# A change to a kernel

A Trainium2 kernel in Tile for eight cores. Each change is traced through the code before it is run; then its result is given, and at the end why.

## The inputs

From the reference program:

~~~python
D_MODEL = 1024
BATCH = 1
SEQ = 512
DEPTH = 2
N_MIXERS = 2
HEAD_DIM = 64
N_MIX_HEADS = 12
N_MEM_HEADS = 4
MEM_LEN = 256
D_MIX = N_MIX_HEADS * HEAD_DIM
D_MEM = N_MEM_HEADS * HEAD_DIM
D_CAT = D_MIX + D_MEM
D_FF = -(-8 * D_MODEL // (3 * 256)) * 256
N_REL_BUCKETS = 32
REL_MAX_EXACT = 16
REL_MAX_DIST = 2048
Q_BLOCK = 128
NSA_KV_HEADS = 2
NSA_GROUP = N_MIX_HEADS // NSA_KV_HEADS
CMP_LEN = 32
CMP_STRIDE = 16
CMP_HIDDEN = 256
SEL_BLOCK = 64
N_SEL = 16
WINDOW = 512
N_BRANCH = 3
FORCE_BONUS = 1e4
NSA_IN = D_MIX + 6 * NSA_KV_HEADS * HEAD_DIM + N_MIX_HEADS * N_BRANCH + D_MEM
Q_LORA = 256
KV_LORA = 128
IDX_HEADS = 8
IDX_DIM = 64
DSA_TOPK = 256
DSA_IN = Q_LORA + KV_LORA + IDX_DIM + IDX_HEADS + D_MEM
N_NSA_LAYERS = (DEPTH + 1) // 2
N_DSA_LAYERS = DEPTH // 2
NEG = -1e30
EPS = 1e-6
kernel_name = 'hybrid_nsa_dsa_memory_trunk'
~~~

The reference program's inputs, by name, type and shape, before any split over the cores:

~~~text
x: bfloat16 [1, 512, 1024]
mem: bfloat16 [1, 256, 1024]
rel_bias: bfloat16 [32, 12]
norm_mix: bfloat16 [2, 1024]
norm_ffn: bfloat16 [2, 1024]
norm_mem: bfloat16 [2, 1024]
w_mem_kv: bfloat16 [2, 1024, 512]
w_out: bfloat16 [2, 1024, 1024]
ffn_gate: bfloat16 [2, 1024, 2816]
ffn_up: bfloat16 [2, 1024, 2816]
ffn_down: bfloat16 [2, 2816, 1024]
nsa_w_in: bfloat16 [1, 1024, 1828]
nsa_gate_b: bfloat16 [1, 36]
nsa_cmp_pos_k: bfloat16 [1, 32, 64]
nsa_cmp_pos_v: bfloat16 [1, 32, 64]
nsa_cmp_k_w1: bfloat16 [1, 2048, 256]
nsa_cmp_k_b1: bfloat16 [1, 256]
nsa_cmp_k_w2: bfloat16 [1, 256, 64]
nsa_cmp_k_b2: bfloat16 [1, 64]
nsa_cmp_v_w1: bfloat16 [1, 2048, 256]
nsa_cmp_v_b1: bfloat16 [1, 256]
nsa_cmp_v_w2: bfloat16 [1, 256, 64]
nsa_cmp_v_b2: bfloat16 [1, 64]
dsa_w_in: bfloat16 [1, 1024, 712]
dsa_q_norm: bfloat16 [1, 256]
dsa_kv_norm: bfloat16 [1, 128]
dsa_w_q_up: bfloat16 [1, 256, 768]
dsa_w_uk: bfloat16 [1, 128, 12, 64]
dsa_w_uv: bfloat16 [1, 128, 12, 64]
dsa_w_q_idx: bfloat16 [1, 256, 512]
dsa_kidx_norm: bfloat16 [1, 64]
norm_final: bfloat16 [1024]
~~~

## The kernel

This version passes the check below. Parts that the changes do not touch are left out, as marked.

~~~python
import math
import ml_dtypes
import numpy as np
import concourse.bass as bass
from concourse import mybir
F32 = mybir.dt.float32
I32 = mybir.dt.int32
F32R = mybir.dt.float32r
BF = mybir.dt.bfloat16
H16 = mybir.dt.float16
AF = mybir.ActivationFunctionType
ALU = mybir.AluOpType
# ... lines 13 to 17 left out
PITCH = 1280
# ... lines 19 to 49 left out
def kernel(tc, ins, outs):
# ... lines 51 to 56 left out
    scr = nc.dram_tensor("bias_scratch", [13, PITCH], BF, kind="Internal")
    import contextlib
    es = contextlib.ExitStack()
    with es:
# ... lines 61 to 63 left out
        def S(name, shape, dt=H16, tag=None):
            return sb.tile(shape, dt, name=name, tag=tag or name)
        def W(tag, shape, dt=H16, bufs=2):
            return wk.tile(shape, dt, name=tag, tag=tag, bufs=bufs)
        def WA(nm, shape, dt=H16):
            return wk.tile(shape, dt, name=nm, tag="WA", bufs=3)
        def WB(nm, shape, dt=H16):
# ... lines 71 to 73 left out
        def PS_():
            return P("S", 3)
# ... lines 76 to 79 left out
        def PM():
            return P("M", 1)
        es.enter_context(tc.manual_schedule())
        pid = nc.sync.partition_id()
        def after(load, ins):
            tc.add_manual_dep(load.ins, ins.ins.name, mybir.DependencyInfo(mybir.DependencyClass.Sync, mybir.DependencyReason.DATA), reason="pace loads")
# ... lines 86 to 98 left out
        for n, nm in enumerate(("norm_mix", "norm_mem", "norm_ffn", "norm_final")):
# ... lines 100 to 103 left out
        def load_norm(eng, n, nm):
            src = ins[nm].rearrange("l (k p) -> (l k) p", p=128) if n < 3 else ins[nm].rearrange("(k p) -> k p", p=128)
            eng.dma_start(out=rows[16 * n:16 * n + src.shape[0], :], in_=src)
        cst = S("cst", [128, 1056], BF)
        xo = S("xo", [64, 1024], BF)
        win = sb.tile([128, 8, 1828], BF, name="win", tag="win")
        wsrc = ins["nsa_w_in"][0].rearrange("(k p) n -> p k n", p=128)
        early = sb.tile([128, 8192], BF, name="early", tag="yrecv")
        memx = early[:, 0:2048].rearrange("p (b d) -> p b d", b=2)
# ... lines 113 to 115 left out
        gb = S("gb", [64, 36], BF)
        tie = S("tie", [64, 512], F32)
        B = S("B", [128, 2, 3, 512], BF)
        cm = S("cm", [64, 256], BF)
        pool.memset(B[:, 0, :, 256:512], NEG)
        nc.scalar.dma_start(out=cst[:], in_=cdram[:, :])
        load_norm(nc.scalar, 0, "norm_mix")
        load_norm(nc.scalar, 1, "norm_mem")
# ... lines 124 to 130 stand in the diff
        q.dma_start(out=w2[0:32, 0:64], in_=ins["nsa_cmp_k_w2"][0])
        q.dma_start(out=w2[32:64, 64:128], in_=ins["nsa_cmp_v_w2"][0])
        q.dma_start(out=rows2[36:37, 0:64], in_=ins["nsa_cmp_k_b2"][0:1, :])
        q.dma_start(out=rows2[36:37, 64:128], in_=ins["nsa_cmp_v_b2"][0:1, :])
        q.dma_start(out=rows2[37:38, 0:32], in_=ins["nsa_cmp_k_b1"][0:1, :])
        q.dma_start(out=rows2[37:38, 32:64], in_=ins["nsa_cmp_v_b1"][0:1, :])
# ... lines 137 to 158 stand in the diff
            load_norm(nc.sync, 3, "norm_final")
            nc.sync.dma_start(out=tie[32:64, :], in_=tdram[:, :])
            nc.sync.dma_start(out=cm[:], in_=bass.AP(scr, 12 * PITCH + 255, [[256, 2], [-1, 32], [1, 256]]))
        def load_wout(l):
            t = sb.tile([128, 8, 1024], BF, name="wout%d" % l, tag="wout")
            src = ins["w_out"][l].rearrange("(k p) n -> p k n", p=128)
            def piece(a):
                return lambda: nc.sync.dma_start(out=t[:, 2 * a:2 * a + 2, :], in_=src[:, 2 * a:2 * a + 2, :])
            return t, [piece(a) for a in range(4)]
        def load_ffn(l):
# ... lines 169 to 171 left out
            return (g, u, d), [
                lambda: nc.sync.dma_start(out=g[:], in_=ins["ffn_gate"][l].rearrange("(k p) n -> p k n", p=128)),
                lambda: nc.sync.dma_start(out=u[:], in_=ins["ffn_up"][l].rearrange("(k p) n -> p k n", p=128)),
                lambda: nc.sync.dma_start(out=d[:, 0:2, :], in_=ins["ffn_down"][l, 0:256, :].rearrange("(k p) n -> p k n", p=128)),
                lambda: nc.sync.dma_start(out=d[0:96, 2, :], in_=ins["ffn_down"][l, 256:352, :]),
# ... lines 177 to 181 left out
        ident = cst[:, 0:128]
# ... lines 183 to 187 left out
        sel = [cst[0:96, 128 + 128 * s:256 + 128 * s] for s in range(3)]
        rsel = cst[:, 512:544]
# ... lines 190 to 201 left out
        def warm(n, bank=PM, src=None):
            p = bank()
            for _ in range(n):
                pe.matmul(p[:], lhsT=(src or cst)[:, 0:128], rhs=(src or cst)[:, 0:512], start=True, stop=True)
        def exchange(dst, src, **kw):
            with tc.collective(replica_groups=GROUPS, shared_outs=[dst], sems=1) as cc:
                inc = cc.remote_dma_broadcast_einops(dst, src, remote_sem=cc.sems[0], **kw)
                cc.wait_inc(cc.sems[0], inc, acquire=[dst])
        def exchanges(parts):
            with tc.collective(replica_groups=GROUPS, shared_outs=[p[0] for p in parts], sems=len(parts)) as cc:
                incs = []
                for n, (dst, src, kw, produce) in enumerate(parts):
                    produce()
                    incs.append(cc.remote_dma_broadcast_einops(dst, src, remote_sem=cc.sems[n], **kw))
                for n, (dst, src, kw, produce) in enumerate(parts):
                    cc.wait_inc(cc.sems[n], incs[n], acquire=[dst])
        def bc(ap2, n):
            return ap2.unsqueeze(2).to_broadcast([ap2.shape[0], ap2.shape[1], n])
        def newton_steps(y, v):
            n = y.shape[-1]
            parts = y.shape[0]
            c = -0.703952253
            a = W("nw_a", [128, 128], F32, bufs=3)[0:parts, 0:n]
            dve.tensor_scalar(y.bitcast(I32), v.bitcast(I32), -0.5, float(0x5F1FFFF9), op0=ALU.mult, op1=ALU.add)
# ... lines 226 to 230 left out
            dve.scalar_tensor_tensor(y, in0=a, scalar=-2.38924456, in1=y, op0=ALU.add, op1=ALU.mult)
            yield
            dve.tensor_tensor(a, y, y, op=ALU.mult)
            yield
            dve.scalar_tensor_tensor(a, in0=a, scalar=-0.5 * c ** 3, in1=v, op0=ALU.mult, op1=ALU.mult)
            yield
            dve.scalar_tensor_tensor(y, in0=a, scalar=1.5 * c, in1=y, op0=ALU.add, op1=ALU.mult)
# ... lines 238 to 250 stand in the diff
                        if next(f[1], fillers) is fillers:
                            fillers.remove(f)
                rnd += 1
        def rstd_of(ss_ap, n, dim, parts=128):
            t = W("rs_t", [128, 64], F32)
            dve.tensor_scalar(t[0:parts, 0:n], ss_ap, 1.0 / dim, EPS, op0=ALU.mult, op1=ALU.add)
# ... lines 257 to 259 left out
        def norm_begin(gkey, bank):
            return {"g": nidx[gkey], "sq": WA("sq", [128, 8, 64], F32R), "hg": WB("hg", [128, 8, 64], F32), "p": bank()}
        def norm_part(nm, h_sb, c0, c1):
            act.activation(nm["sq"][:, c0:c1], h_sb[:, c0:c1], AF.Square)
            pool.tensor_tensor(nm["hg"][:, c0:c1], h_sb[:, c0:c1], bc(vecs[:, nm["g"] + c0:nm["g"] + c1], 64), op=ALU.mult)
            for k in range(c0, c1):
                pe.matmul(nm["p"][:, 0:64], lhsT=ones_r[:], rhs=nm["sq"][:, k, :], start=(k == 0), stop=(k == 7))
        def norm_rstd(nm):
            r = rstd_of(nm["p"][:, 0:64], 64, 1024)
            return lambda n: r[:].unsqueeze(1).to_broadcast([128, n, 64])
        def split(src, hi, lo, scale=1.0):
            act.mul(hi, src, scale)
            if len(src.shape) == 4:
                for h in range(src.shape[1]):
                    dve.scalar_tensor_tensor(lo[:, h], in0=src[:, h], scalar=scale, in1=hi[:, h], op0=ALU.mult, op1=ALU.subtract)
            else:
                dve.scalar_tensor_tensor(lo, in0=src, scalar=scale, in1=hi, op0=ALU.mult, op1=ALU.subtract)
# ... lines 277 to 280 left out
        rk = rmem[:, :, 0:256].bitcast(H16)
        rv0 = rmem[:, :, 256:384]
        rv1 = rmem[:, :, 384:448].bitcast(H16)
        def mem_stats():
            ss = W0["ss"] = W("mss", [128, 2], F32)
            junk = early[:, 7168:8192]
            for b in range(2):
                act.activation(junk, memx[:, b, :], AF.Square, accum_out=ss[:, b:b + 1])
        def g_mem_scale():
            ss = W0["ss"]
            t = W("mrs_t", [128, 2], F32)
            dve.tensor_scalar(t[:], ss[:], 1.0 / 1024, EPS, op0=ALU.mult, op1=ALU.add)
            yield
            r = W("mrs_r", [128, 2], F32)
            yield from newton_steps(r[:], t[:])
            yield
            rb = W("mrb", [128, 2, 128], F32, bufs=1)
            for b in range(2):
                dve.tensor_scalar(rb[:, b], ones_f[:], r[:, b:b + 1], None, op0=ALU.mult)
            yield
            pr = PF()
            for b in range(2):
                pe.matmul(pr[:, 128 * b:128 * b + 128], lhsT=rb[:, b], rhs=idf[:], start=True, stop=True)
            yield
            rT = W("mrT", [64, 256], F32, bufs=1)
            act.copy(rT[:], pr[0:64, 0:256])
            W0["r"], W0["rT"] = r, rT
        def g_mem_T():
            wg32 = early[:, 5120:7168].bitcast(F32).rearrange("p (l k n) -> p l k n", l=2, k=8)
            wgh = W0["wgh"] = W("wgh", [128, 2, 8, 64], H16, bufs=1)
            wgl = W0["wgl"] = W("wgl", [128, 8, 64], H16, bufs=1)
            for b in range(2):
                for k4 in range(2):
                    p = PF()
                    for k in range(4):
                        kk = 4 * k4 + k
                        pe.matmul(p[:, 128 * k:128 * k + 128], lhsT=memx[:, b, 128 * kk:128 * kk + 128], rhs=ident, start=True, stop=True)
                    yield
                    (act.copy if k4 else dve.tensor_copy)(memT[:, 4 * k4:4 * k4 + 4, 128 * b:128 * b + 128], p[:].rearrange("p (k m) -> p k m", k=4))
                    yield
                l = b
                o = nidx[("norm_mem", l)]
                pool.tensor_tensor(wg32[:, l], wmem[:, l], bc(vecs[:, o:o + 8], 64), op=ALU.mult)
                yield
                act.copy(wgh[:, l], wg32[:, l])
                if l == 0:
                    pool.tensor_tensor(wgl[:], wg32[:, 0], wgh[:, 0], op=ALU.subtract)
                yield
        def g_memory():
            snd = W("msnd", [128, 448], F32, bufs=1)
            sk = snd[:, 0:256].bitcast(H16).rearrange("p (l m) -> p l m", l=2)
            sv0 = snd[:, 256:384].rearrange("p (b d) -> p b d", b=2)
            sv1 = snd[:, 384:448].bitcast(H16).rearrange("p (b d) -> p b d", b=2)
            pool.memset(sk[64:128, 1, :], 0.0)
            wgh, wgl, r, rT = W0["wgh"], W0["wgl"], W0["r"], W0["rT"]
            for l in range(2):
                ws = [wgh[:, l], wgl[:]][0:2 - l]
                n = 8 * len(ws)
                p = PF()
                i = 0
                for w in ws:
                    for k in range(8):
                        pe.matmul(p[0:64, 0:256], lhsT=w[:, k, :], rhs=memT[:, k, :], start=(i == 0), stop=(i == n - 1))
                        i += 1
                    yield
                if l == 0:
                    k32 = W("k32", [64, 256], F32, bufs=1)
                    dve.tensor_tensor(k32[:], p[0:64, 0:256], rT[0:64, :], op=ALU.mult)
                    yield
                    act.copy(sk[0:64, 0, :], k32[:])
                    yield
                    dve.tensor_tensor(sk[64:128, 0, :], k32[:], sk[0:64, 0, :], op=ALU.subtract)
                else:
                    dve.tensor_tensor(sk[0:64, 1, :], p[0:64, 0:256], rT[0:64, :], op=ALU.mult)
                p = PF()
                for b in range(2):
                    i = 0
                    for w in ws:
                        for k in range(8):
                            pe.matmul(p[:, 64 * b:64 * b + 64], lhsT=memT[:, k, 128 * b:128 * b + 128], rhs=w[:, k, :], start=(i == 0), stop=(i == n - 1))
                            i += 1
                    yield
                sv = sv0 if l == 0 else sv1
                dve.tensor_tensor(sv, p[:, 0:128].rearrange("p (b d) -> p b d", b=2), bc(r[:, 0:2], 64), op=ALU.mult)
                yield
            exchange(rmem[:], snd[:], repeat="R p f -> S p R f")
            W0["mem"] = True
# ... lines 368 to 374 left out
        def mem_attend(l, qm, OT, rk, rv):
            p = PF()
            for hm in range(4):
                st = 64 * (hm % 2)
                t = hm // 2
                pe.matmul(p[st:st + 64, 256 * t:256 * t + 256], lhsT=qm[:, hm, :], rhs=rk[0:64, hm, 256:512], start=True, stop=True)
# ... lines 381 to 384 left out
            Pm = WB("mP", [128, 2, 256], H16)
# ... lines 386 to 389 left out
            ds = []
            for t in range(2):
                d = W("diag", [128, 128], H16, bufs=4)
                dve.tensor_scalar(d[:], id16[:], rc[:, t:t + 1], None, op0=ALU.mult)
                ds.append(d)
            yield
            pt = PT()
            for t in range(2):
                for b in range(2):
                    d = ds[t]
                    pe.matmul(pt[:, 128 * (2 * t + b):128 * (2 * t + b) + 128], lhsT=Pm[:, t, 128 * b:128 * b + 128], rhs=d[:], start=True, stop=True)
            PT16 = WB("mPT", [128, 2, 2, 128], H16)
            act.copy(PT16[:], pt[:].rearrange("p (t b r) -> p t b r", t=2, b=2))
            po = PM()
            for hm in range(4):
                st = 64 * (hm % 2)
                t = hm // 2
# ... lines 407 to 425 stand in the diff
        ffn_gates = []
        YP = ((0, 4), (4, 6), (6, 8))
        def ffn(l, hT, wts, nm):
            wg, wu, wd = wts
            np_ = 2 if l == 0 else 1
            hs = [W("hn", [128, 8, 64], H16) for _ in range(np_)]
            ev = sb.tile([128, 8192], H16, name="ev%d" % l, tag="ev")
            warm(17 - 3 * l)
            rb = norm_rstd(nm)
            hg = nm["hg"]
            def hi(kh):
                cs = slice(4 * kh, 4 * kh + 4)
                return lambda: dve.tensor_tensor(hs[0][:, cs], hg[:, cs], rb(4), op=ALU.mult)
            def lo():
                dve.tensor_tensor(hg[:], hg[:], rb(8), op=ALU.mult)
                dve.tensor_tensor(hs[1][:], hg[:], hs[0][:], op=ALU.subtract)
# ... lines 442 to 444 left out
            if l == 0:
                evl = ev[:, 4096:8192].rearrange("p (r k i) -> p r k i", r=8, k=8)
                parts.append((evl.rearrange("p r k i -> p r (k i)"), hs[1][:].rearrange("p k i -> p (k i)"), ag, lo))
            exchanges(parts)
            srcs = [[evp[0][:, :, k, :] for k in range(4)], [evp[1][:, :, k, :] for k in range(4)]]
            if l == 0:
                srcs.append([evl[:, :, k, :] for k in range(8)])
            acts = [sb.tile([128, 3, 512], H16, name="act%d_%d" % (l, i), tag="actT%d" % i) for i in range(np_)]
            ms = [128, 128, 96]
            pgs = [[PS_(), PS_()], [PS_(), PF()], [PT(), PT()]]
            for i, src in enumerate(srcs):
                for t in range(3):
                    m = ms[t]
                    for w, p in ((wg, pgs[t][0]), (wu, pgs[t][1])):
                        for kk, x in enumerate(src):
                            k = 4 * i + kk if i < 2 else kk
                            mm = pe.matmul(p[0:m, :], lhsT=w[:, k, 128 * t:128 * t + m], rhs=x, start=(i == 0 and kk == 0), stop=(i == len(srcs) - 1 and k == 7))
                            if i == len(srcs) - 1 and t == 0 and kk == 0 and w is wg:
                                ffn_gates.append(mm)
            for t in range(3):
# ... lines 465 to 468 left out
                gs = WB("gs", [128, 512], F32)
# ... lines 470 to 494 left out
            def down(n):
                a0, b0 = YP[n]
                def go():
                    dps = [f() for f in banks[n]]
                    for tt in ((0, 1), (2,)):
                        for c in range(b0 - a0):
                            cc = a0 + c
# ... lines 502 to 506 left out
                            if t == 2:
                                src = p[:].rearrange("p (r i) -> p r i", r=8)
# ... lines 509 to 530 left out
        warm(4, src=wtile)
# ... lines 532 to 538 left out
        hT = S("hT", [128, 8, 64], F32)
# ... lines 540 to 550 left out
        dve.tensor_tensor(xl[:], hg[:], xn[:], op=ALU.subtract)
        warm(2)
# ... lines 553 to 555 left out
        warm(6)
        rs0 = rstd_of(p2[:, 0:64], 64, 1024)
        def rbc(n):
            return rs0[:].unsqueeze(1).to_broadcast([128, n, 64])
        def proj(p_ap, c0, m):
            i = 0
            for xx in (xn, xl):
                for k in range(8):
                    last = pe.matmul(p_ap, lhsT=win[:, k, c0:c0 + m], rhs=xx[:, k, :], start=(i == 0), stop=(i == 15))
                    i += 1
            return last
        snd = W("snd", [128, 384], F32, bufs=1)
        kvs = snd[:, 0:256].bitcast(H16).rearrange("p (n i) -> p n i", n=8)
        pack = sb.tile([128, 4096], F32, name="pack", tag="ev")
        pk8 = pack[:, 0:3072].rearrange("p (r f) -> p r f", r=8)
        kvr = pk8[:, :, 0:256].bitcast(H16).rearrange("p r (n i) -> p r n i", n=8)
# ... lines 572 to 578 stand in the diff
            lastv = proj(pv[:, 64 * br:64 * br + 64], 1152 + 256 * br, 128)
        dve.tensor_copy(hT[:], px)
        kr = W("kr", [128, 4, 64], F32, bufs=1)
        kt16 = W("kt16", [128, 4, 64], H16, bufs=1)
        dve.tensor_tensor(kr[:], pk[:, 0:256].rearrange("p (n i) -> p n i", n=4), rbc(4), op=ALU.mult)
        act.copy(kt16[:], kr[:])
        dve.tensor_tensor(snd[:, 256:384].rearrange("p (n i) -> p n i", n=2), pv[:, 0:128].rearrange("p (n i) -> p n i", n=2), rbc(2), op=ALU.mult)
        for g in range(2):
            gs = slice(64 * g, 64 * g + 64)
            act.copy(kvs[0:64, g:4:2, :], kt16[gs, 0:2])
            dve.tensor_tensor(kvs[64:128, g:4:2, :], kr[gs, 0:2], kt16[gs, 0:2], op=ALU.subtract)
# ... lines 590 to 598 stand in the diff
        Qm2 = S("Qm2", [128, 4, 64])
        pq = PS_()
# ... lines 601 to 618 stand in the diff
        gl = W("gl", [64, 36], F32)
        gates = S("gates", [128, 2, 3, 3], F32)
        def g_gates():
            pr = PF()
            pe.matmul(pr[0:64, 0:1], lhsT=rs0[0:1, :], rhs=ones_f[0:1, 0:1], start=True, stop=True)
            i = 0
            for xx in (xn, xl):
                for k in range(8):
                    pe.matmul(pr[0:64, 64:100], lhsT=xx[:, k, :], rhs=win[:, k, 1536:1572], start=(i == 0), stop=(i == 15))
                    i += 1
            for t in range(2):
                proj(pr[:, 128 + 64 * t:192 + 64 * t], 1572 + 128 * t, 128)
            yield
            rc = W("rc64", [64, 1], F32)
            dve.tensor_copy(rc[:], pr[0:64, 0:1])
            yield
            dve.scalar_tensor_tensor(gl[:], in0=pr[0:64, 64:100], scalar=rc[:], in1=gb[:], op0=ALU.mult, op1=ALU.add)
            qm = W("qm32", [128, 2, 64], F32, bufs=1)
            dve.scalar_tensor_tensor(qm[:], in0=pr[:, 128:256].rearrange("p (j i) -> p j i", j=2), scalar=0.125, in1=rbc(2), op0=ALU.mult, op1=ALU.mult)
            yield
            act.activation(gl[:], gl[:], AF.Tanh, scale=0.5)
            yield
            dve.tensor_scalar(gl[:], gl[:], 0.5, 0.5, op0=ALU.mult, op1=ALU.add)
            yield
            for h in range(2):
                for hh in range(4):
                    pool.tensor_copy(gates[32 * hh:32 * hh + 32, h], gl[32 * h:32 * h + 32, :].rearrange("p (t a b) -> p t a b", t=3, a=4)[:, :, hh, :])
            for e in range(2):
                st = slice(64 * e, 64 * e + 64)
                ot = slice(64 - 64 * e, 128 - 64 * e)
                act.copy(Qm1[st, e:4:2, :], qm[st])
                yield
                dve.tensor_tensor(Qm2[st, e:4:2, :], qm[st], Qm1[st, e:4:2, :], op=ALU.subtract)
                pool.tensor_copy(Qm1[ot, e:4:2, :], Qm1[st, e:4:2, :])
                pool.tensor_copy(Qm2[ot, e:4:2, :], Qm2[st, e:4:2, :])
                yield
# ... lines 655 to 662 left out
        def g_values():
            for br in range(2):
                vn = WB("vn", [128, 512], F32)
                dve.tensor_copy(vn[:].rearrange("p (h r i) -> p h r i", h=2, r=8), vr[:, :, br, :].rearrange("p r (h i) -> p h r i", h=2))
                yield
                pt = PT()
                for kb in range(4):
                    pe.transpose(pt[:, 128 * kb:128 * kb + 128], vn[:, 128 * kb:128 * kb + 128], idf[:])
                yield
                act.copy(Vt[br][:], pt[:].rearrange("p (k d) -> p k d", k=4))
                yield
        def g_compress():
            for h in range(2):
                src = kvr[:, :, 4:8, :].rearrange("p r n (g x) -> p r (n g) x", g=2)[:, :, :, 16 * h:16 * h + 16]
# ... lines 677 to 685 left out
            cs = W("cs", [128, 64], F32)
# ... lines 687 to 726 left out
        JS = [(h, T) for h in range(2) for T in range(3)]
# ... lines 728 to 735 left out
        def g_cmp():
# ... lines 737 to 747 left out
            dve.tensor_tensor(kcf[64:128], kcv[0:64, :], kcf[0:64], op=ALU.subtract)
# ... lines 749 to 752 left out
            for j, (h, T) in enumerate(JS):
                scores(pcv[:, j, 0:31], T, h, lambda g: kc[:, g, :], B[:, h, T, 31:512:16])
# ... lines 755 to 758 left out
            csub = W("csub", [128, 6, 31], F32, bufs=1)
            dve.tensor_tensor(csub[:], pcv[:, :, 0:31], bc(cmx[:], 31), op=ALU.subtract)
            yield
            Pc = W("Pc", [128, 6, 31], F32, bufs=1)
            act.activation(Pc[:], csub[:], AF.Exp)
            yield
            dve.tensor_reduce(csum[:], Pc[:], axis=AX.X, op=ALU.add)
            for a2 in range(2):
# ... lines 767 to 770 left out
                if a2 == 0:
                    dve.reciprocal(csum[:], csum[:])
                else:
                    dve.scalar_tensor_tensor(csum[:], in0=cmx[:], scalar=-1e29, in1=csum[:], op0=ALU.is_gt, op1=ALU.mult)
# ... lines 775 to 782 stand in the diff
        def g_item(j):
            h, T = JS[j]
            nk = 256 * (h + 1)
            w = 64 * len(PARTS[T])
            P32s, sms, pts = [], [], []
            for br in range(2):
                s = PS_()
# ... lines 790 to 795 stand in the diff
                P32 = WA("P32", [128, 512], F32)
                sm = W("sm", [128, 1], F32, bufs=8)
                ex = act.activation(P32[:, 0:nk], s[:, 0:nk], AF.Exp, bias=nm[:], scale=1.0, accum_out=sm[:])
                if pending:
                    after(pending.pop(0)(), ex)
                P32s.append(P32)
                sms.append(sm)
                yield
            scs = []
            for br in range(2):
                pts.append(transpose32(P32s[br], nk // 128))
                sc = W("sc", [128, 1], F32, bufs=8)
                dve.reciprocal(sc[:], sms[br][:])
                scs.append(sc)
                yield
            po = PM()
            for br in range(2):
                dve.tensor_tensor(scs[br][:], scs[br][:], gates[:, h, T, 1 + br:2 + br], op=ALU.mult)
                for kb in range(nk // 128):
                    pe.matmul(po[:, 128 * br:128 * br + w], lhsT=pts[br][:, kb, :], rhs=Vt[br][:, kb, vcols(T)], start=(kb == 0), stop=(kb == nk // 128 - 1))
            if not W0["oc"]:
                W0["late"].append(j)
            for n, (g, a0, a1) in enumerate(PARTS[T]):
                rs_ = slice(32 * a0, 32 * a1)
                if W0["oc"]:
                    dve.scalar_tensor_tensor(o32[rs_, j, :], in0=po[rs_, 64 * n:64 * n + 64], scalar=scs[0][rs_], in1=oc32[rs_, j, :], op0=ALU.mult, op1=ALU.add)
                else:
                    dve.tensor_scalar(o32[rs_, j, :], po[rs_, 64 * n:64 * n + 64], scs[0][rs_], None, op0=ALU.mult)
                dve.scalar_tensor_tensor(o32[rs_, j, :], in0=po[rs_, 128 + 64 * n:192 + 64 * n], scalar=scs[1][rs_], in1=o32[rs_, j, :], op0=ALU.mult, op1=ALU.add)
        def g_cmpout():
            po = PF()
# ... lines 827 to 844 left out
        def g_emit(js):
# ... lines 846 to 863 left out
            for j in js:
                h, T = JS[j]
# ... lines 866 to 870 left out
        def g_mem0():
            while not W0.get("mem"):
                yield
            p = PS_()
            for hm in range(4):
                st = 64 * (hm % 2)
                t = hm // 2
                for i, q in enumerate((Qm1, Qm2)):
                    pe.matmul(p[st:st + 64, 256 * t:256 * t + 256], lhsT=q[:, hm, :], rhs=rk[:, hm, 0:256], start=(i == 0), stop=(i == 1))
            nm = W("mnm", [128, 2], F32)
            dve.tensor_reduce(nm[:], p[:].rearrange("p (t m) -> p t m", t=2), axis=AX.X, op=ALU.max, negate=True)
            sm = W("msm", [128, 2], F32)
            Pm = WA("P32", [128, 512], F32)
            for t in range(2):
                act.activation(Pm[:, 256 * t:256 * t + 256], p[:, 256 * t:256 * t + 256], AF.Exp, bias=nm[:, t:t + 1], scale=1.0, accum_out=sm[:, t:t + 1])
            yield
            rc = W("mrc", [128, 2], F32)
            dve.reciprocal(rc[:], sm[:])
            PTm = transpose32(Pm, 4)
            yield
            po = PM()
            for t in range(2):
                for b in range(2):
                    pe.matmul(po[:, 128 * t:128 * t + 128], lhsT=PTm[:, 2 * t + b, :], rhs=rv0[:, 4 + 2 * t:6 + 2 * t, 64 * b:64 * b + 64], start=(b == 0), stop=(b == 1))
            o = W("o32m", [128, 2, 64], F32, bufs=1)
            for t in range(2):
                for e in range(2):
                    st = slice(64 * e, 64 * e + 64)
                    dve.tensor_scalar(o[st, t, :], po[st, 128 * t + 64 * e:128 * t + 64 * e + 64], rc[st, t:t + 1], None, op0=ALU.mult)
            yield
            oh = W("omh", [128, 2, 64], H16, bufs=1)
            olo = W("oml", [128, 2, 64], H16, bufs=1)
            dve.tensor_copy(oh[:], o[:])
            dve.tensor_tensor(olo[:], o[:], oh[:], op=ALU.subtract)
            yield
            p = PF()
            for i, oo in enumerate((oh, olo)):
                for t in range(2):
                    for e in range(2):
                        pe.matmul(p[64 * e:64 * e + 64, 128 * i + 64 * t:128 * i + 64 * t + 64], lhsT=oo[:, t, :], rhs=id16[:, 64 * e:64 * e + 64], start=True, stop=True)
            yield
            act.copy(OTh[:, 6:8, :], p[:, 0:128].rearrange("p (t i) -> p t i", t=2))
            dve.tensor_copy(OTl[:, 6:8, :], p[:, 128:256].rearrange("p (t i) -> p t i", t=2))
        def g_tail():
            yield from g_compress()
            for _ in range(7):
                yield
            yield from g_cmp()
            yield from g_cmpout()
            W0["oc"] = True
            emitted = 0
            while emitted < 6:
                if W0["done"] > emitted:
                    js = list(range(emitted, min(W0["done"], emitted + 4)))
                    emitted = js[-1] + 1
                    yield from g_emit(js)
                else:
                    yield
        W0["oc"] = False
        W0["late"] = []
        W0["done"] = 0
# ... lines 932 to 950 stand in the diff
                n1.update(norm_begin(("norm_mix", 1), PM))
            norm_part(n1, hT, a, b)
            warm(3, PF)
        yr0 = ffn(0, hT, ffn0, nmf)
        warm(4, PF)
        y_sum0(yr0, l1_norm_part)
        l1w = sb.tile([128, 9792], BF, name="l1w", tag="win")
# ... lines 958 to 962 left out
        d = nc.sync.dma_start(out=dwin, in_=ins["dsa_w_in"][0].rearrange("(k p) n -> p k n", p=128))
        after(d, ffn_gates[0])
        nc.sync.dma_start(out=wqu, in_=ins["dsa_w_q_up"][0].rearrange("(k p) n -> p k n", p=128))
        nc.sync.dma_start(out=wqi, in_=ins["dsa_w_q_idx"][0].rearrange("(k p) n -> p k n", p=128))
        nc.sync.dma_start(out=wuk, in_=ins["dsa_w_uk"][0].rearrange("r h d -> r (h d)"))
        nc.sync.dma_start(out=wuv, in_=ins["dsa_w_uv"][0].rearrange("r h d -> r (h d)"))
        wout1, pieces = load_wout(1)
        for f in pieces:
            f()
        wukT = sb.tile([64, 12, 128], H16, name="wukT", tag="PcT")
        xn1 = W("hn", [128, 8, 64], H16)
        xl1 = W("hn", [128, 8, 64], H16)
        v1 = W("rs_t", [128, 64], F32)
        dve.tensor_scalar(v1[:], n1["p"][:, 0:64], 1.0 / 1024, EPS, op0=ALU.mult, op1=ALU.add)
        y1 = W("rs_r", [128, 64], F32)
        dve.tensor_scalar(y1[:].bitcast(I32), v1[:].bitcast(I32), -0.5, float(0x5F1FFFF9), op0=ALU.mult, op1=ALU.add)
        dve.tensor_tensor(n1["hg"][:], n1["hg"][:], y1[:].unsqueeze(1).to_broadcast([128, 8, 64]), op=ALU.mult)
# ... lines 980 to 999 left out
        def proj1(p_ap, c0, c1, precise=False):
# ... lines 1001 to 1024 left out
        for a, dim, src in ((0, 128, pn[:, 0:64]), (1, 64, pn[:, 64:128])):
# ... lines 1026 to 1030 left out
        for _ in ga:
# ... lines 1032 to 1038 left out
        for _ in gb_:
# ... lines 1040 to 1061 left out
        p = PS_()
        for j in range(4):
            i = 0
            for cc in (cq, cql):
                for k in range(2):
                    pe.matmul(p[:, 64 * j:64 * j + 64], lhsT=wqi[:, k, 128 * j:128 * j + 128], rhs=cc[:, k, :], start=(i == 0), stop=(i == 3))
# ... lines 1068 to 1073 left out
        for e in range(2):
            st = slice(64 * e, 64 * e + 64)
            ot = slice(64 - 64 * e, 128 - 64 * e)
            pqi = p[st, 0:256].rearrange("p (j h i) -> p h j i", j=4, h=2)
            act.copy(QI1[st, :, e:8:2, :], pqi)
            pool.tensor_copy(QI1[ot, :, e:8:2, :], QI1[st, :, e:8:2, :])
            halves.append((st, ot, pqi))
        for e, (st, ot, pqi) in enumerate(halves):
            for h in range(2):
                dve.tensor_tensor(QI2[st, h, e:8:2, :], pqi[:, h], QI1[st, h, e:8:2, :], op=ALU.subtract)
            act.copy(QI2[ot, :, e:8:2, :], QI2[st, :, e:8:2, :])
        qm1 = W("qm", [64, 4, 64], H16)
        dve.scalar_tensor_tensor(qm1[:], in0=pm1[0:64, 0:256].rearrange("p (j i) -> p j i", j=4), scalar=0.125, in1=rho[0:64].unsqueeze(1).to_broadcast([64, 4, 64]), op0=ALU.mult, op1=ALU.mult)
        wr = W("wr", [128, 2, 2], F32)
        for h in range(2):
            for hh in range(4):
                pool.tensor_copy(wr[32 * hh:32 * hh + 32, h, :], wi[32 * h:32 * h + 32, hh:8:4])
        wsel = W("wsel", [128, 2, 2, 32], F32)
# ... lines 1092 to 1098 stand in the diff
        sco = S("sco", [96, 256], F32, tag="o32")
        kview = ckr[:, :, 1, :].rearrange("p r (h i) -> p h r i", h=2)
        rls = []
        for s in range(3):
            h = 0 if s == 0 else 1
            khalf = 1 if s == 2 else 0
            rl = WA("rl", [128, 2, 256], F32)
            pl = PS_()
            for t in range(2):
                for i, q in enumerate((QI1, QI2)):
                    pe.matmul(pl[:, 256 * t:256 * t + 256], lhsT=q[:, h, 4 * t:4 * t + 4, :], rhs=kview[:, khalf], start=(i == 0), stop=(i == 1))
            act.activation(rl[:], pl[:].rearrange("p (t n) -> p t n", t=2), AF.Relu)
            rls.append((h, rl))
        for s, (h, rl) in enumerate(rls):
# ... lines 1113 to 1115 left out
            dve.tensor_tensor(sco[32 * s:32 * s + 32, :], pr_[0:32, 0:256], scmask[:, s], op=ALU.add)
        next(ma)
        for _ in ma:
            pass
        q2 = W("q2", [64, 12, 64], H16, bufs=1)
# ... lines 1121 to 1142 left out
        order = (3, 4, 5, 0, 1, 2)
        pre = {}
        def pre_scores(j):
            h, T = JS[j]
            s = PS_()
            nk = 256 * (h + 1)
            pe.matmul(s[:, 0:nk], lhsT=qa[:, h, 4 * T:4 * T + 4, :], rhs=cn[:, 0:nk], start=True, stop=False, skip_group_check=True)
            pe.matmul(s[:, 0:nk], lhsT=ident, rhs=B[:, h, T, 0:nk], start=False, stop=False, skip_group_check=True)
            pre[j] = s
        ol = S("ol", [128, 12, 64], tag="Q2")
        for j in order[0:3]:
# ... lines 1154 to 1166 left out
        dve.tensor_tensor(mg[32:64, 127:128], lst[32:64, 127:128], l2[32:64, 127:128], op=ALU.max)
        thr = S("thr", [96, 1], F32)
        dve.tensor_copy(thr[0:32, :], lst[0:32, 127:128])
        dve.tensor_reduce(thr[32:64, :], mg[32:64, :], axis=AX.X, op=ALU.max)
# ... lines 1171 to 1181 stand in the diff
            if j not in pre:
                pre_scores(j)
            s = pre[j]
            for kh in range(h + 1):
                ks = slice(256 * kh, 256 * kh + 256)
                pe.matmul(s[:, ks], lhsT=sel[h + kh], rhs=selm[:], start=False, stop=True, skip_group_check=True)
            nm = W("nm", [128, 1], F32, bufs=4)
            dve.tensor_reduce(nm[:], s[:, 0:nk], axis=AX.X, op=ALU.max, negate=True)
            Pt = WA("Pt", [128, 512], H16)
            sm = W("sm", [128, 1], F32, bufs=8)
            act.activation(Pt[:, 0:nk], s[:, 0:nk], AF.Exp, bias=nm[:], scale=1.0, accum_out=sm[:])
            yield
            sc = W("sc", [128, 1], F32, bufs=8)
            dve.reciprocal(sc[:], sm[:])
            d = W("diag", [128, 128], H16, bufs=4)
            pool.tensor_scalar(d[:], id16[:], sc[:], None, op0=ALU.mult)
            yield
            pt = PT()
            for kb in range(nk // 128):
                pe.matmul(pt[:, 128 * kb:128 * kb + 128], lhsT=Pt[:, 128 * kb:128 * kb + 128], rhs=d[:], start=True, stop=True)
            PTt = WB("PTt", [128, 4, 128], H16)
# ... lines 1203 to 1219 stand in the diff
        nc.sync.dma_start(out=gtok, in_=ins["norm_final"].rearrange("(o n) -> o n", o=1).to_broadcast([64, 1024]))
        for ch in range(2):
            p = PT()
            for c in range(4):
                pe.transpose(p[0:64, 128 * c:128 * c + 128], hT[:, 4 * ch + c, :], idf[:])
            act.copy(htok[:, 512 * ch:512 * ch + 512], p[0:64, :])
        yr1 = ffn(1, hT, ffn1, nmf)
        ss = W("fss", [64, 4], F32)
        fin = [PT(), PT()]
        hsum = [WA("hsum", [64, 512], F32) for _ in range(2)]
        hgt = [WB("hgt", [64, 512], F32) for _ in range(2)]
        junk = WA("fjunk", [64, 512], F32)
        for n, (a, b) in enumerate(YP):
# ... lines 1233 to 1235 left out
            ch = a // 4
            cs = slice(128 * a - 512 * ch, 128 * b - 512 * ch)
            gs = slice(128 * a, 128 * b)
            dve.tensor_tensor(hsum[ch][:, cs], fin[ch][0:64, cs], htok[:, gs], op=ALU.add)
            act.activation(junk[:, cs], hsum[ch][:, cs], AF.Square, accum_out=ss[:, n:n + 1])
            pool.tensor_tensor(hgt[ch][:, cs], hsum[ch][:, cs], gtok[:, gs], op=ALU.mult)
        dve.tensor_reduce(ss[:, 3:4], ss[:, 0:3], axis=AX.X, op=ALU.add)
        r = rstd_of(ss[:, 3:4], 1, 1024, parts=64)
        os_ = [WB("os%d" % q, [64, 512], BF) if q else WA("os%d" % q, [64, 512], BF) for q in range(2)]
        orv = sb.tile([64, 2, 8, 512], BF, name="orv", tag="wout")
# ... lines 1246 to 1253 left out
~~~

## The check

Each version is built for the chip and then run in the instruction-level simulator with its race detector on. The run must end, and the outputs must be finite and agree with the reference within bounds. A version can fail by a data race, a semaphore race, a deadlock, NaN or inf, wrong values, a read of memory that it has not written, or a refusal by the build. The simulator fills memory that was never written with NaN and refuses most reads of bytes that still belong to an earlier tile. Tile gives a tile its slot at its first write; tiles of one tag take their slots in the order in which the code first writes them, while other ready work may be reordered; a deadlock over slots is found when the kernel is built.

## Change 1, to the kernel above

~~~diff
--- before.py
+++ after.py
@@ -124,7 +124,8 @@
         nc.scalar.dma_start(out=relb[:, 0:12], in_=ins["rel_bias"][:, :])
         nc.sync.dma_start(out=xo[0:32, :], in_=ins["x"][0, bass.ds(pid * 32, 32), :])
         nc.sync.dma_start(out=xo[32:64, :], in_=ins["x"][0, bass.ds(pid * 32 + 256, 32), :])
-        nc.sync.dma_start(out=win[:, :, 768:1536], in_=wsrc[:, :, 768:1536])
+        for c0 in (768, 1152):
+            nc.sync.dma_start(out=win[:, :, c0:c0 + 384], in_=wsrc[:, :, c0:c0 + 384])
         q = nc.gpsimd
         q.dma_start(out=rows2[0:16, :], in_=ins["nsa_cmp_pos_k"][0].rearrange("(m a) d -> m (a d)", a=2))
         q.dma_start(out=rows2[16:32, :], in_=ins["nsa_cmp_pos_v"][0].rearrange("(m a) d -> m (a d)", a=2))
@@ -137,22 +138,25 @@
         q.dma_start(out=rows2[32:34, :], in_=ins["dsa_q_norm"][0].rearrange("(k p) -> k p", p=128))
         q.dma_start(out=rows2[34:35, :], in_=ins["dsa_kv_norm"][0:1, :])
         q.dma_start(out=rows2[35:36, :].rearrange("p (a d) -> p a d", a=2), in_=ins["dsa_kidx_norm"][0:1, :].unsqueeze(1).to_broadcast([1, 2, 64]))
+        def load_bias(h):
+            ts = []
+            for T in range(3):
+                nk = 256 * (h + 1)
+                src = bass.AP(scr, 4 * T * PITCH + 511 - 256 * h, [[PITCH, 4], [-1, 32], [1, nk]])
+                ts.append(nc.sync.dma_start(out=B[:, h, T, 0:nk], in_=src))
+            return ts[0]
         def loads_b():
             nc.sync.dma_start(out=scr[:, bass.ds(pid * 32, 1024)], in_=gtab[:])
             nc.sync.dma_start(out=win[:, :, 0:384], in_=wsrc[:, :, 0:384])
-            nc.sync.dma_start(out=memx, in_=ins["mem"][0].rearrange("(b p) d -> p b d", p=128))
+            nc.sync.dma_start(out=win[:, :, 384:768], in_=wsrc[:, :, 384:768])
+            load_bias(0)
+        def loads_c(gate):
+            t = nc.sync.dma_start(out=memx, in_=ins["mem"][0].rearrange("(b p) d -> p b d", p=128))
+            after(t, gate)
             nc.sync.dma_start(out=wmem, in_=ins["w_mem_kv"].rearrange("l (k p) n -> p l k n", p=128))
-        def loads_c(gate):
-            t = nc.sync.dma_start(out=win[:, :, 384:768], in_=wsrc[:, :, 384:768])
-            after(t, gate)
-            for h in range(2):
-                for T in range(3):
-                    nk = 256 * (h + 1)
-                    src = bass.AP(scr, 4 * T * PITCH + 511 - 256 * h, [[PITCH, 4], [-1, 32], [1, nk]])
-                    nc.sync.dma_start(out=B[:, h, T, 0:nk], in_=src)
-                if h == 0:
-                    nc.sync.dma_start(out=win[:, :, 1536:1828], in_=wsrc[:, :, 1536:1828])
-                    nc.sync.dma_start(out=gb[:], in_=ins["nsa_gate_b"][0:1, :].to_broadcast([64, 36]))
+            nc.sync.dma_start(out=win[:, :, 1536:1828], in_=wsrc[:, :, 1536:1828])
+            nc.sync.dma_start(out=gb[:], in_=ins["nsa_gate_b"][0:1, :].to_broadcast([64, 36]))
+            load_bias(1)
             nc.sync.dma_start(out=w1[:, 0], in_=ins["nsa_cmp_k_w1"][0].rearrange("(m p) h -> p m h", p=128))
             nc.sync.dma_start(out=w1[:, 1], in_=ins["nsa_cmp_v_w1"][0].rearrange("(m p) h -> p m h", p=128))
             load_norm(nc.sync, 2, "norm_ffn")
@@ -238,13 +242,13 @@
         def rsqrt_newton(y, v):
             for _ in newton_steps(y, v):
                 pass
-        def run(tasks, fillers=()):
+        def run(tasks, fillers=(), oldest=False):
             tasks = [(a, g) for a, g in tasks]
             fillers = [(a, g) for a, g in fillers]
             rnd = 0
             while tasks or fillers:
                 live = [t for t in tasks if t[0] <= rnd]
-                for t in live[::-1] or [None]:
+                for t in (live if oldest else live[::-1]) or [None]:
                     if t and next(t[1], tasks) is tasks:
                         tasks.remove(t)
                     for f in [f for f in fillers if f[0] <= rnd]:
@@ -407,19 +411,19 @@
                 for b in range(2):
                     pe.matmul(po[st:st + 64, 64 * t:64 * t + 64], lhsT=rv[:, 4 + hm, 64 * b:64 * b + 64], rhs=PT16[:, t, b, st:st + 64], start=(b == 0), stop=(b == 1))
             act.copy(OT[:, 6:8, :], po[:, 0:128].rearrange("p (t i) -> p t i", t=2))
-        def proj_out(OTs, hT, wout, gkey):
-            p = PM()
+        def proj_out(OT, hT, wout, gkey):
             nm = norm_begin(gkey, PF)
-            n = 8 * len(OTs)
+            n = OT.shape[2] // 64
+            ps_ = [PM(), PS_()]
             for ch in range(2):
-                for c in range(4 * ch, 4 * ch + 4):
-                    i = 0
-                    for OT in OTs:
-                        for k in range(8):
-                            pe.matmul(p[:, 64 * c:64 * c + 64], lhsT=wout[:, k, 128 * c:128 * c + 128], rhs=OT[:, k, :], start=(i == 0), stop=(i == n - 1))
-                            i += 1
+                for c in range(4):
+                    cc = 4 * ch + c
+                    for k in range(8):
+                        pe.matmul(ps_[ch][:, 64 * n * c:64 * n * (c + 1)], lhsT=wout[:, k, 128 * cc:128 * cc + 128], rhs=OT[:, k, :], start=(k == 0), stop=(k == 7))
                 cs = slice(4 * ch, 4 * ch + 4)
-                dve.tensor_tensor(hT[:, cs], hT[:, cs], p[:, 256 * ch:256 * ch + 256].rearrange("p (c i) -> p c i", c=4), op=ALU.add)
+                pv_ = ps_[ch][:, 0:256 * n].rearrange("p (c a i) -> p c a i", c=4, a=n)
+                for a in range(n):
+                    dve.tensor_tensor(hT[:, cs], hT[:, cs], pv_[:, :, a, :], op=ALU.add)
             for ch in range(2):
                 norm_part(nm, hT, 4 * ch, 4 * ch + 4)
             return nm
@@ -572,7 +576,7 @@
         vr = pk8[:, :, 256:384].rearrange("p r (n i) -> p r n i", n=2)
         rawN = pack[:, 3072:4096].bitcast(H16).rearrange("p (n h r x) -> p n h r x", n=8, h=2, r=8)
         pk = PS_()
-        for n, c0 in enumerate((1024, 1280, 768, 896)):
+        for n, c0 in ((2, 768), (3, 896), (0, 1024), (1, 1280)):
             proj(pk[:, 64 * n:64 * n + 64], c0, 128)
         pv = PS_()
         for br in range(2):
@@ -590,9 +594,9 @@
             for par in range(2):
                 ds = slice(64 * par, 64 * par + 64)
                 act.copy(kvs[ds, 4:6, 32 * g:32 * g + 32], kt16[gs, 2:4, par:64:2])
-                dve.tensor_tensor(kvs[ds, 6:8, 32 * g:32 * g + 32], kr[gs, 2:4, par:64:2], kt16[gs, 2:4, par:64:2], op=ALU.subtract)
+                last_kv = dve.tensor_tensor(kvs[ds, 6:8, 32 * g:32 * g + 32], kr[gs, 2:4, par:64:2], kt16[gs, 2:4, par:64:2], op=ALU.subtract)
         exchange(pk8, snd[:], repeat="R p f -> S p R f")
-        mem_stats()
+        loads_c(last_kv)
         Q1 = S("Q1", [128, 2, 12, 32])
         Q2 = S("Q2", [128, 2, 12, 32])
         Qm1 = S("Qm1", [128, 4, 64])
@@ -601,18 +605,16 @@
         def g_q():
             q32 = WA("q32", [128, 6, 64], F32)
             for j in range(6):
-                mm = proj(pq[:, 64 * j:64 * j + 64], 128 * j, 128)
-                if j == 2:
-                    loads_c(mm)
+                proj(pq[:, 64 * j:64 * j + 64], 128 * j, 128)
                 yield
             dve.scalar_tensor_tensor(q32[:], in0=pq[:, 0:384].rearrange("p (j i) -> p j i", j=6), scalar=0.125, in1=rbc(6), op0=ALU.mult, op1=ALU.mult)
             yield
-            for e in range(2):
-                st = slice(64 * e, 64 * e + 64)
-                ot = slice(64 - 64 * e, 128 - 64 * e)
+            strips = [(slice(64 * e, 64 * e + 64), slice(64 - 64 * e, 128 - 64 * e)) for e in range(2)]
+            for e, (st, ot) in enumerate(strips):
                 act.copy(Q1[st, :, e:12:2, :], q32[st].rearrange("p j (h i) -> p h j i", h=2))
                 pool.tensor_copy(Q1[ot, :, e:12:2, :], Q1[st, :, e:12:2, :])
-                yield
+            yield
+            for e, (st, ot) in enumerate(strips):
                 for h in range(2):
                     dve.tensor_tensor(Q2[st, h, e:12:2, :], q32[st, :, 32 * h:32 * h + 32], Q1[st, h, e:12:2, :], op=ALU.subtract)
                 act.copy(Q2[ot, :, e:12:2, :], Q2[st, :, e:12:2, :])
@@ -775,8 +777,9 @@
                 act.copy(PcT[:, 3 * a2:3 * a2 + 3, :], pt[0:31, 0:384].rearrange("p (a r) -> p a r", a=3))
                 yield
             dve.tensor_tensor(csum[:], csum[:], gates[:, :, :, 0].rearrange("p h t -> p (h t)"), op=ALU.mult)
-        OTh = W("OT", [128, 8, 64])
-        OTl = W("OT", [128, 8, 64])
+        OT2 = W("OT", [128, 8, 128], bufs=1)
+        OTh = OT2[:, :, 0:64]
+        OTl = OT2[:, :, 64:128]
         wout0, pending = load_wout(0)
         ffn0, more = load_ffn(0)
         pending += more
@@ -790,6 +793,7 @@
                 def keys(g):
                     kview = kvr[:, :, 2 * br + g, :].rearrange("p r (h i) -> p h r i", h=2)
                     return kview if h == 1 else kview[:, 0]
+                pe.matmul(s[:, 0:nk], lhsT=cst[:, 0:128], rhs=cst[:, 0:nk], start=True, stop=True)
                 scores(s[:, 0:nk], T, h, keys, B[:, h, T, 0:nk])
                 nm = W("nm", [128, 1], F32, bufs=4)
                 dve.tensor_reduce(nm[:], s[:, 0:nk], axis=AX.X, op=ALU.max, negate=True)
@@ -932,19 +936,19 @@
         def g_item_(j):
             yield from g_item(j)
             W0["done"] += 1
-        gq = g_q()
-        for _ in range(3):
-            next(gq)
-        run([(0, g_mem_scale()), (0, g_mem_T())])
-        gm = g_memory()
-        next(gm)
-        next(gm)
-        run([(0, gq)])
+        def g_memall():
+            mem_stats()
+            yield
+            yield from g_mem_T()
+            yield from g_mem_scale()
+            yield from g_memory()
+        for _ in g_q():
+            pass
         gt = g_tail()
-        run([(2 * j, g_item_(j)) for j in range(6)] + [(12, g_mem0())],
-            [(0, gt), (0, g_gates()), (0, g_values()), (0, gt), (0, gm)])
+        run([(2 * j, g_item_(j)) for j in range(6)] + [(9, g_mem0())],
+            [(4, gt), (5, g_gates()), (0, g_values()), (4, gt), (3, g_memall())])
         load_vecs2()
-        nmf = proj_out([OTh, OTl], hT, wout0, ("norm_ffn", 0))
+        nmf = proj_out(OT2, hT, wout0, ("norm_ffn", 0))
         n1 = {}
         def l1_norm_part(a, b):
             if not n1:
@@ -1092,7 +1096,7 @@
         for h in range(2):
             for t in range(2):
                 dve.tensor_scalar(wsel[:, h, t, :], rsel, wr[:, h, t:t + 1], None, op0=ALU.mult)
-        OT1 = W("OT", [128, 8, 64], H16)
+        OT1 = W("OT", [128, 8, 128], H16, bufs=1)[:, :, 0:64]
         ma = mem_attend(1, qm1, OT1, rk, rv1)
         warm(5)
         next(ma)
@@ -1171,11 +1175,7 @@
         dve.tensor_copy(thr[64:96, :], thr[32:64, :])
         selm = S("selm", [96, 256], BF)
         dve.tensor_scalar(selm[:], sco[:], thr[:], NEG, op0=ALU.is_lt, op1=ALU.mult)
-        warm(36)
-        def g_warm1():
-            for _ in range(14):
-                warm(1)
-                yield
+        warm(30)
         def g_item1(j):
             h, T = JS[j]
             nk = 256 * (h + 1)
@@ -1203,17 +1203,18 @@
             (act.copy if T % 2 else dve.tensor_copy)(PTt[:, 0:nk // 128, :], pt[:, 0:nk].rearrange("p (k r) -> p k r", r=128))
             yield
             po = PF()
+            pe.matmul(po[:], lhsT=cst[:, 0:128], rhs=cst[:, 0:512], start=True, stop=True)
             for kb in range(nk // 128):
                 pe.matmul(po[:, 0:128], lhsT=ckv[:, kb, :], rhs=PTt[:, kb, :], start=(kb == 0), stop=(kb == nk // 128 - 1))
             act.copy(ol[:, 4 * T:4 * T + 4, 32 * h:32 * h + 32], po[:, 0:128].rearrange("p (a i) -> p a i", a=4))
-        run([(n, g_item1(j)) for n, j in enumerate(order)], [(0, g_warm1())])
+        run([(2 * (n // 3), g_item1(j)) for n, j in enumerate(order)], oldest=True)
         p = PF()
         for hd in range(12):
             st = 64 * (hd % 2)
             t = hd // 2
             pe.matmul(p[st:st + 64, 64 * t:64 * t + 64], lhsT=wuv[:, 64 * hd:64 * hd + 64], rhs=ol[:, hd, :], start=True, stop=True)
         dve.tensor_copy(OT1[:, 0:6, :], p[:, 0:384].rearrange("p (j i) -> p j i", j=6))
-        nmf = proj_out([OT1], hT, wout1, ("norm_ffn", 1))
+        nmf = proj_out(OT1, hT, wout1, ("norm_ffn", 1))
         fin_t = sb.tile([128, 1536], F32, name="fin_t", tag="B")
         htok = fin_t[0:64, 0:1024]
         gtok = fin_t[0:64, 1024:1536].bitcast(BF)
~~~

### Trace

1. Hunks in order.
   - `win[:, :, 768:1536]` becomes two DMAs of 384 columns.
   - `load_bias(h)` is new. `loads_b` now carries win 384:768 and bias 0. `loads_c` carries memx, wmem, win 1536:1828, gb and bias 1.
   - `run` gains `oldest`.
   - `proj_out` takes one tile and uses banks M and S plus F.
   - The `pk` projections are reordered.
   - `mem_stats()` leaves its place; `loads_c(last_kv)` replaces it.
   - `g_q` splits its strips differently.
   - `OT` becomes one [128, 8, 128] tile with bufs=1.
   - A dummy matmul enters `g_item`, and another enters `g_item1`.
   - `g_memall` becomes a filler, with new start rounds.
   - `OT1` is a slice of an OT tile.
   - `g_warm1` goes, and `g_item1` starts in groups of three.

2. win split: c0=768 covers 768:1152 and c0=1152 covers 1152:1536. The projections read 768:896, 896:1024, 1024:1152 and 1280:1408, and pv reads 1152 + 256*br for 128, so 1152:1280 and 1408:1536. Every range lies inside the two loads.

3. Are the other win columns loaded before use? `loads_b` writes 0:384 and 384:768, and `g_q` reads 128*j up to 768. Columns 1536:1828 and gb come in `loads_c`, traced before `g_gates`, which reads 1536:1572 and 1572:1828. The call site of `loads_b` is left out. No printed name moves ahead of its load.

4. Bias scratch: does `load_bias(0)` now race with the write `out=scr[:, bass.ds(pid * 32, 1024)]`? Both are on the sync queue, and the Trainium skill's DMA page says that two DMAs on one queue are not ordered in completion, so a tracked dependency is needed. Formerly the bias reads stood behind a gate on a matmul that had read from win 0:384; `load_bias(0)` no longer does. The order therefore rests on the tracking of RAW dependencies over `scr`, which the move does not remove. B[:, 0, :, 0:256] is DMA-written and 256:512 is memset; they are disjoint. B[:, 1] takes 0:512.

5. `loads_c(last_kv)`: `last_kv` is bound in the loop (g=1, par=1), a DVE subtract traced earlier. The gate points backwards, so it closes no cycle. `load_bias` returns a value that nobody needs.

6. Memory path: `mem_stats` sets `W0["ss"]`, `g_mem_T` sets wgh and wgl, `g_mem_scale` reads ss and sets r and rT, and `g_memory` reads all four. `yield from` keeps that order. memx occupies early 0:2048, wg32 5120:7168 and junk 7168:8192; they are disjoint. The place of wmem is left out, but its load is traced before round 3.

7. `g_mem0` at round 9: does it starve or take a WA slot too early? It loops on `W0.get("mem")`. An item takes five `next` calls, so live tasks from round 3 number 2, 3, 2, 3, 2, 3, 3, 4, 3, 3, 2, 2: 32 filler steps by the end of round 14. `g_memall` has 1 + 12 yields, then about 10 in the scale part (some Newton lines are left out), then 7 + 4 in `g_memory`: about 34. So mem turns True about when item 5 ends (rounds 10 to 14), and its P32 arrives with the items' slots released or nearly so. As long as `g_mem0` is live it remains a task, so fillers keep stepping; no endless loop.

8. P32 slots for the items: round 2 writes item 1's first tile, the third live, and then item 0 transposes its first. Round 3 writes item 1's second into the slot just freed. Three bufs suffice; this stagger is unaltered.

9. F banks: fillers hold them across yields. `g_mem_T` holds one from its matmuls to the copy of the next step, and `g_gates` holds `pr` from its first step to its third. A third holder among the `gt` parts could stall PE while DVE waits behind later PE work. The buffer count of PF and the body of `g_compress` are left out. In the printed lines gates takes F at round 5 and memory takes none then, and `g_cmpout` comes after compress, seven yields and cmp. No printed line completes a cycle.

10. `proj_out`, n=2: `64 * n * c` gives 0:128 to 384:512 of a bank, 512 fp32 = 2 KiB, exactly one bank. The view `(c a i)` with a=2 has OTh in a=0 and OTl in a=1, as `OTh = OT2[:, :, 0:64]` lays them. Two DVE adds follow, each with one PSUM operand. For n=1 the range is 0:256. Each group runs k=0 start to k=7 stop before the next begins in its bank, so a later clear of written bits harms no open sum. Banks M, S and F are released by the adds and the norm.

11. OT with bufs=1: OT2's last reader is `proj_out` of layer 0. OT1 is first written in `mem_attend`, later. Bytes: 8*128*2 = 2048, equal to two former tiles of 1024. Rows 0:6 come from `g_emit` (its lines are left out) and 6:8 from `g_mem0`.

12. Dummy matmuls: `cst[:, 0:128]` against `cst[:, 0:nk]`, nk 256 or 512, into s; cst is fully loaded by DMA. Then `scores` writes s on the same engine; the Trainium skill's PSUM page has matmul writes land in issue order, and a `start` overwrites. The opening flag in `scores` is left out; the real product was to replace the bank's stale contents before as well, with set bits left by earlier tiles, so it must start afresh. In `g_item1`, `po[:, 0:128]` opens with `start=(kb == 0)`, which overwrites, and only 0:128 is read.

13. `g_q`: Q1 for both strips is written before any Q2 subtract, which reads `Q1[st]`. The index e keeps even and odd heads apart. Closed by the order of the two loops.

14. `g_item1` by groups: round 0 runs step 1 of items 0, 1, 2 (three Pt in WA, three S banks from `pre`). Round 2 runs their step 3, which reads Pt, then items 3, 4, 5 take Pt and S, both already released, since oldest goes first. diag: three per group out of four; the first three are read in round 2, the next written in round 3.

15. PTt: three are written in round 2 and read in round 3. WB's count is left out. Were it two, item 2's DVE copy would wait for item 0's `po` matmul; PE reaches that after the score matmuls of items 3 to 5, which need only S banks freed by round 0's Exp. PE does not depend on the waiting DVE, so the copy proceeds. The ol copies on ACT follow Exps that follow that copy; no loop. Even the tight case drains.

16. Weighing: the riskiest new access is `load_bias(0)` reading `scr` straight after its write, closed by the tracked dependency of step 4. Slot pressure in F among fillers is the remaining doubt and rests on unprinted lines. Indices, flags and lifetimes close, so the forecast is a pass.

Verdict before the run: it passes the check (chance of passing: 72 in 100).

### Result

The version read memory that it had not written, or went out of bounds.

~~~text
concourse.bass_interp.WorkerFailure: Worker process crashed during simulation: 1 (exit code 1), 2 (exit code 1), 3 (exit code 1), 4 (exit code 1), 5 (exit code 1), 6 (exit code 1), 7 (exit code 1), 8 (exit code 1)
Worker 1 raised RuntimeError: Attempt to read data for sbuf tensor gates_369 (id: 48) accessed memory that's uninitialized
(The other workers' errors are in this exception's `raised`, and on stderr.)
~~~

## Trying a fix

The message says that an access to the tile `gates` found bytes never written. `g_gates` writes it with `pool.tensor_copy` in its sixth step, after five yields. `g_item` reads `gates[:, h, T, 1 + br:2 + br]` in its fifth step, which for item 0 falls in round 4. Change 1 moved `g_gates` from start round 0 to 5, so that read is traced before any write and has no dependency to wait for. A filler steps once after each live task, newest task first. Rounds 2 and 3 have two tasks each, and in round 4 items 2 and 1 run before item 0. Starting at 2 gives 2 + 2 + 2 = 6 steps, exactly enough; starting at 3 gives 4. The repair must put the copies before that read. Start round 2 does so and keeps the filler delayed. `g_values` has eight steps by then, and the read in `g_cmp` comes later.

~~~diff
--- before.py
+++ after.py
@@ -947,5 +947,5 @@
         gt = g_tail()
         run([(2 * j, g_item_(j)) for j in range(6)] + [(9, g_mem0())],
-            [(4, gt), (5, g_gates()), (0, g_values()), (4, gt), (3, g_memall())])
+            [(4, gt), (2, g_gates()), (0, g_values()), (4, gt), (3, g_memall())])
         load_vecs2()
         nmf = proj_out(OT2, hT, wout0, ("norm_ffn", 0))
~~~

The sixth step of `g_gates` now precedes item 0's last step, so every partition of `gates` is written before its first read. Its bank F is last read in its third step, early in round 3, before `g_mem_T` takes one, so pressure on F falls. Its loads are already traced by `loads_c`. What remains is a second fault hidden by the first, likely in left-out parts of `g_cmpout` and `g_emit`. Chance of passing: 77 in 100.

The patched version passed the check.

The run confirms that `gates` is written before its first read and shows no second fault; it was not run on a chip. Start round 2 cures the order and gives up three rounds of the later start. It leaves no spare step; round 1 or 0 would. For "`g_values` has eight steps by then": eight calls are due, but it has six yields and ends on the seventh.

## Why change 1 failed

In Tile the dependencies follow the order in which the code emits instructions, so a read emitted before the first write gets nothing to wait for. Before the change `(0, g_gates())` protected the read: six filler steps over rounds 0 to 3 emitted the copies just before round 4.

By the code a chip would be harmed too (not run): the multiply would take whatever bytes lie in `gates` as branch weights.

The trace in hindsight. No step compared the start of `g_gates` with its consumers. Step 1 listed "new start rounds"; steps 7 and 9 used them only for slots, banks and the memory path. Step 3 checked only what `g_gates` reads, not who reads its output. Step 7 stated "An item takes five `next` calls" and step 9 put gates "at round 5"; the two side by side put the read before the write. The printed `(5, g_gates())`, the `f[0] <= rnd` filter and the `gates[...]` operand in `g_item` were enough.

Step 16 therefore ranked the wrong access as riskiest and wrongly said that lifetimes close. The live counts of step 7 (32 filler steps) recount correctly. The F-bank doubt of step 9 was not borne out, since a deadlock over slots is found when the kernel is built and the failing version reached the simulator. The patched version does not test an overlap of `g_gates` and `g_mem_T` in F: its `g_gates` last reads the bank in its third step, before `g_mem_T` takes one.

To carry over. When a change moves the start round of a generator that is interleaved with others, count the steps until it has emitted the writes that each consumer reads, and check that they come before that read, down to the order of the steps within a round.
